# A change to a kernel

A Trainium2 kernel in raw Bass. Each change is traced through the code before it is run; then its result is given, and at the end why.

## The inputs

From the reference program:

~~~python
D_MODEL = 2048
BATCH = 1
SEQ = 256
DEPTH = 1
HEAD_DIM = 64
A_HEADS = 16
A_KV_HEADS = 4
A_WINDOW = 128
A_BLOCK = 128
B_HEADS = 8
B_BLOCK = 256
B_TOPK = 3
B_QCHUNK = 32
C_HEADS = 8
C_LATENT = 128
IDX_HEADS = 8
IDX_DIM = 32
C_TOPK_MAX = 256
C_QCHUNK = 128
REL_BUCKETS = 32
REL_MAX_DIST = 2048
N_ATTN_HEADS = A_HEADS + B_HEADS + C_HEADS
PEER_HEADS = 8
PEER_KEYS = 128
PEER_N = PEER_KEYS * PEER_KEYS
PEER_QDIM = 256
PEER_TOPK = 16
PEER_TCHUNK = 128
EPS = 1e-6
NEG = -1e30
IN_SPLITS = (A_HEADS * HEAD_DIM, A_KV_HEADS * HEAD_DIM, A_KV_HEADS * HEAD_DIM,
             B_HEADS * HEAD_DIM, B_HEADS * HEAD_DIM, B_HEADS * HEAD_DIM,
             C_HEADS * HEAD_DIM, C_LATENT, IDX_HEADS * IDX_DIM, IDX_DIM, IDX_HEADS,
             D_MODEL, D_MODEL, D_MODEL)
IN_COLS = sum(IN_SPLITS)
kernel_name = "hybrid_gated_swa_moba_dsa_peer"
_drawn_inputs = setup_inputs
def setup_inputs(seed: int = 0) -> dict:
    key = jax.random.key(seed)
    ks = jax.random.split(key, 18)
    def nrm(k, shape, scale):
        return jax.random.normal(k, shape, jnp.float32) * scale
    L = DEPTH
    return {
        "x": nrm(ks[0], (BATCH, SEQ, D_MODEL), 1.0),
        "rel_bias": nrm(ks[1], (REL_BUCKETS, N_ATTN_HEADS), 0.5),
        "g_mix": 1.0 + nrm(ks[2], (L, D_MODEL), 0.02),
        "w_in": nrm(ks[3], (L, D_MODEL, IN_COLS), D_MODEL ** -0.5),
        "a_sinks": nrm(ks[4], (L, A_HEADS), 0.5),
        "c_lat_gain": 1.0 + nrm(ks[5], (L, C_LATENT), 0.02),
        "c_w_uk": nrm(ks[6], (L, C_LATENT, C_HEADS, HEAD_DIM), C_LATENT ** -0.5),
        "c_w_uv": nrm(ks[7], (L, C_LATENT, C_HEADS, HEAD_DIM), C_LATENT ** -0.5),
        "w_br_a": nrm(ks[8], (L, A_HEADS * HEAD_DIM, D_MODEL), (A_HEADS * HEAD_DIM) ** -0.5),
        "w_br_b": nrm(ks[9], (L, B_HEADS * HEAD_DIM, D_MODEL), (B_HEADS * HEAD_DIM) ** -0.5),
        "w_br_c": nrm(ks[10], (L, C_HEADS * HEAD_DIM, D_MODEL), (C_HEADS * HEAD_DIM) ** -0.5),
        "w_out": nrm(ks[11], (L, D_MODEL, D_MODEL), D_MODEL ** -0.5),
        "g_ffn": 1.0 + nrm(ks[12], (L, D_MODEL), 0.02),
        "peer_w_q": nrm(ks[13], (L, D_MODEL, PEER_HEADS * PEER_QDIM), D_MODEL ** -0.5),
        "peer_sub_keys": nrm(ks[14], (L, PEER_HEADS, 2, PEER_KEYS, PEER_QDIM // 2), (PEER_QDIM // 2) ** -0.5),
        "peer_u": nrm(ks[15], (L, PEER_N, D_MODEL), D_MODEL ** -0.5),
        "peer_v": nrm(ks[16], (L, PEER_N, D_MODEL), 0.25),
        "g_final": 1.0 + nrm(ks[17], (D_MODEL,), 0.02),
    }
def setup_inputs(seed=0):
    import zlib
    import numpy as np
    out = dict(_drawn_inputs(seed))
    spreads = {}
    factors = {'a_sinks': 23.462, 'c_lat_gain': 5.347, 'g_ffn': 10.319, 'g_final': 7.969}
    for name, (base, spread) in spreads.items():
        noise = np.random.default_rng([zlib.crc32(name.encode()), seed]).standard_normal(out[name].shape)
        drawn = base * np.exp(spread * noise) if base else spread * noise
        out[name] = __import__('jax').numpy.asarray(drawn.astype(out[name].dtype))
    for name, factor in factors.items():
        out[name] = (out[name] * factor).astype(out[name].dtype)
    return out
~~~

## The kernel

This version passes the check below. Parts that the changes do not touch are left out, as marked.

~~~python
import math
from contextlib import ExitStack
import numpy as np
import concourse.bass as bass
from concourse import mybir
F32 = mybir.dt.float32
FR = mybir.dt.float32r
U32 = mybir.dt.uint32
ALU = mybir.AluOpType
ACT = mybir.ActivationFunctionType
AX = mybir.AxisListType
P = 128
# ... lines 13 to 21 left out
PH, PKEYS, PTOP = 8, 128, 16
EPS = 1e-6
NEG = -1e30
SCALE = HD ** -0.5
IDX_SCALE = (IDX_DIM ** -0.5) * (IDX_HEADS ** -0.5)
TAKEN = -3.0e38
# ... lines 28 to 40 left out
NRAW, NHL = 4, 2
# ... lines 42 to 53 left out
V_COLS = V_C + C_HEADS * HD
PICK_STEPS = 13
COMPARED = 9
PICKS = PH * PTOP
GTOK = 4
GROUPS = P // GTOK
# ... lines 60 to 67 stand in the diff
W_INC = 48
RING = 4
NU = NT * PH
RING_U = 8
# ... lines 72 to 84 stand in the diff
        return 3 <= u < PH - 1 and k in (4, 11) or u == PH - 1 and k in (6, 11) or u == 2 and k in (5, 11)
    return k in (2, 7, 12) and (u, k) not in ((8, 2), (11, 12))
def on_pe(u, k):
    return 3 <= u < PH - 1 and k in (0, 3, 6, 9, 12) or u == PH - 1 and k in (0, 3, 5, 8) or u == 2 and k in (9, 12)
def next_dots(n):
    return [m for m in range(n + 1, min(n + 6, len(EARLY))) if not on_pool(*EARLY[m]) and not on_pe(*EARLY[m])][:2]
def dve_dots(u, k):
    return sum(1 for at in EARLY if at <= (u, k) and not on_pool(*at) and not on_pe(*at))
def pe_dots(u, k):
    return sum(1 for at in EARLY if at <= (u, k) and on_pe(*at))
def pool_dots(u, k):
    return sum(1 for at in EARLY if at <= (u, k) and on_pool(*at))
EARLY_DOTS = dve_dots(N_EARLY, 0)
N_FEW = 2 * PTOP
HALVES = [(n, half) for n in range(len(EARLY)) if on_pool(*EARLY[n]) for half in range(2)]
HALF_AT = [next_dots(n)[half] for n, half in HALVES]
assert HALF_AT == sorted(set(HALF_AT))
FREE_AT = [n + (6 if on_pool(*EARLY[n]) else 3.5 if on_pe(*EARLY[n]) else 0) for n in range(len(EARLY))]
def slot_order():
    freed = sorted(range(len(EARLY)), key=lambda n: FREE_AT[n])
    slots = []
    for n in range(len(EARLY)):
# ... lines 107 to 113 left out
FREED, SLOT = slot_order()
def pick_plan():
    order = []
    for u in range(1, NU):
# ... lines 118 to 122 left out
    order.append((NU - 1, PICK_STEPS - 1))
# ... lines 124 to 139 left out
POOL_WORK = sorted([(at, True, n, half) for (n, half), at in zip(HALVES, HALF_AT)] + [(at + 0.5, False, u, 0) for u, at in COMPARED_AT.items()])
# ... lines 141 to 150 left out
def build(nc, x, rel_bias, g_mix, w_in, a_sinks, c_lat_gain, c_w_uk, c_w_uv, w_br_a, w_br_b, w_br_c,
# ... lines 152 to 155 left out
    def at(name, kib, shape, dt=F32):
        return nc.alloc_sbuf_tensor_at(name, shape, dt, offset=base + int(kib * K))
# ... lines 158 to 207 left out
    subk = at("subk", 112, [P, 2 * PH, P])
# ... lines 209 to 215 left out
    sc = at("sc", 160, [P, NU * 2 * PKEYS])
# ... lines 217 to 228 left out
    key_all = at("key_all", 184, [P, 2, NU * PTOP])
    subkT = at("subkT", 192, [P, 2 * PH, P])
    idx_all = at("idx_all", 200, [P, NU * PTOP], U32)
    cw_all = at("cw_all", 201, [P, NU * PTOP])
    tv = at("tv", 202.0625, [P, 2, PTOP])
    ti = at("ti", 202.1875, [P, 2, PTOP], U32)
    ti_f = at("ti_f", 202.6875, [P, 2, PTOP])
    ts = at("ts", 202.4375, [P, PTOP])
    tp = at("tp", 202.5, [P, PTOP], U32)
    thl = at("thl", 202.5625, [P, 2, PTOP], U32)
    pick2 = at("pick2", 202.0625, [P, 3, HD])
# ... lines 240 to 246 stand in the diff
    ntop = at("ntop", 203.6875, [P, 1])
    rsum_u = at("rsum_u", 203.75, [P, 1])
    one_col = at("one_col", 203.875, [P, 1])
    one_root = at("one_root", 205.25, [P, 1])
    part = at("part", 205.4375, [P, NT, NWIDE])
# ... lines 252 to 254 left out
    row_ring = [at(f"row_ring{i}", kib, [P, D]) for i, kib in enumerate(ROW_AT)]
    v_raw = [at(f"v_raw{i}", kib, [P, D]) for i, kib in enumerate(V_AT)]
    v_lo = [at(f"v_lo{i}", kib, [P, D], FR) for i, kib in enumerate(V_AT)]
    v_hi = [at(f"v_hi{i}", kib, [P, D], FR) for i, kib in enumerate(VH_AT)]
    c_hi = [at(f"c_hi{i}", kib, [P, NT, P], FR) for i, kib in enumerate((205.46875, 202.0625, 88, 89))]
    c_lo = [at(f"c_lo{i}", kib, [P, NT, P], FR) for i, kib in enumerate((206.46875, 204, 90, 91))]
    x1f = [at(f"x1f{t}", kib, [P, D]) for t, kib in enumerate((72, 8))]
    gfin = at("gfin", 16, [P, D])
    outst = [at(f"outst{t}", kib, [P, D]) for t, kib in enumerate((128, 168))]
    ps = ctx.enter_context(nc.psum_tensor("ps", [P, 8, 512], F32))
    J, S_BANK, O_BANK, T_BANK, PT_BANK = 0, 2, 4, 5, 6
# ... lines 266 to 350 left out
    ex_ok = sem("ex_ok")
    idx_ok = sem("idx_ok")
# ... lines 353 to 356 left out
    dot_ok = sem("dot_ok")
    nt_ok = sem("nt_ok")
    hp_ok = sem("hp_ok")
    sqd_ok = sem("sqd_ok")
    arg_ok = sem("arg_ok")
    th_ok = sem("th_ok")
# ... lines 363 to 386 left out
    diag_ok = sem("diag_ok")
    sum_dot = sem("sum_dot")
# ... lines 389 to 408 left out
    def span(start, size):
        return slice(start, start + size) if isinstance(start, int) else bass.ds(start, size)
    def wait(eng, s, value):
        if not isinstance(value, int) or value > 0:
            eng.wait_ge(s, value)
    def gate_on(eng, s, value, passed):
        if isinstance(value, int):
            return wait(eng, s, value)
        eng.wait_ge(s, value)
        eng.sem_inc(passed, 1)
    def row_slot(n):
        return n % 2 if n < 12 else n % RING
# ... lines 421 to 426 left out
    def op_done(eng, n):
        if n < LATE_OPS:
            eng.wait_ge(dot_ok, EARLY_DOTS + n + 1)
        else:
            eng.wait_ge(row_ok, n - LATE_OPS + 1)
    def attention_bodies(eng, body):
        for kind, (first, bodies, _) in LOOPS.items():
# ... lines 434 to 449 left out
    def _(sp):
# ... lines 451 to 456 left out
        for n, c in enumerate(FIRST_COLS):
            wait(sp, lo_done, n - NRAW + 1)
            sp.dma_start(raw[:, n % NRAW], w_in_v[:, :, c:c + P]).then_inc(raw_in[n % NRAW], W_INC)
        def body(kind, i, b):
# ... lines 461 to 463 left out
            for j, c in enumerate(cols):
                sp.wait_ge(lo_done, 8 * b + (N_FIRST + j - NRAW + 1))
                sp.dma_start(raw[:, j % NRAW], w_in_v[:, :, span(c, P)]).then_inc(raw_in[j % NRAW], W_INC)
        attention_bodies(sp, body)
        def branch(i):
            for j in range(NRAW):
                sp.wait_ge(lo_done, NRAW * i + (N_BR + j - NRAW + 1))
                for v, k0, k1 in br_v:
                    sp.dma_start(raw[:, j, k0:k1], v[:, :, span(P * NRAW * i + P * j, P)]).then_inc(raw_in[j], W_INC // 3)
        peeled(sp, NK // NRAW, branch)
        def project(i):
            for j in range(NRAW):
                sp.wait_ge(lo_done, NRAW * i + (N_OUT + j - NRAW + 1))
                sp.dma_start(raw_wide[:, j], w_out_v[:, NRAW * j:NRAW * (j + 1), span(WIDE * i, WIDE)]).then_inc(raw_in[j], W_INC)
# ... lines 478 to 501 left out
        sp.wait_ge(idx_ok, NU)
        sp.wait_ge(s2_ev, 2 * PH)
# ... lines 504 to 525 left out
    def _(pool):
# ... lines 527 to 532 left out
        def mask_bias(g):
# ... lines 534 to 537 left out
            nc.gpsimd.tensor_tensor(cbias[:, :, 0:T], bias_st[:, g % 2], m1, ALU.add).then_inc(cb_ok, 1)
            nc.gpsimd.tensor_tensor(cbias[:, :, T:3 * P], bias_st[:, g % 2, :, P:T], m0, ALU.add).then_inc(cb_ok, 1)
# ... lines 540 to 558 left out
        def merge(i):
            for j in range(NRAW):
                m = NRAW * i + j
                wait(pool, m_lo, m - NRAW + 1)
                pool.wait_ge(m_mul, m + 1)
                nc.gpsimd.tensor_tensor(mtmp[:, j % 2, 0], mtmp[:, j % 2, 0], mtmp[:, j % 2, 1], ALU.add).then_inc(m_sum, 1)
                pool.wait_ge(m_sum, 2 * m + 1)
                nc.gpsimd.tensor_tensor(msum[:, j], mtmp[:, j % 2, 0], mtmp[:, j % 2, 2], ALU.add).then_inc(m_sum, 1)
# ... lines 567 to 580 left out
        def resolve(u):
            pool.wait_ge(cmp_ok, u)
            nc.gpsimd.tensor_tensor(pick[:, :, :, :], pick[:, :, :, :], ti_f[:, :, :].unsqueeze(2).to_broadcast([P, 2, PTOP, PTOP]), ALU.mult).then_inc(pk_pool, 1)
            for n, width in enumerate((8, 4, 2)):
                pool.wait_ge(pk_pool, 4 * (u - 1) + n + 1)
                nc.gpsimd.tensor_tensor(pick[:, :, :, 0:width], pick[:, :, :, 0:width], pick[:, :, :, width:2 * width], ALU.add).then_inc(pk_pool, 1)
            pool.wait_ge(pk_pool, 4 * u)
            nc.gpsimd.tensor_tensor(key_all[:, :, PTOP * u:PTOP * u + PTOP].unsqueeze(3), pick[:, :, :, 0:1], pick[:, :, :, 1:2], ALU.add).then_inc(res_ok, 1)
# ... lines 589 to 595 left out
        for n, (u, k) in enumerate(EARLY):
# ... lines 597 to 601 left out
            while work_done < len(POOL_WORK) and POOL_WORK[work_done][0] <= (FREE_AT[freed] if freed >= 0 else freed):
                _, halved, m, half = POOL_WORK[work_done]
# ... lines 604 to 612 left out
            if k == 0:
                pool.wait_ge(idx_ok, u + 1)
            if N_FEW <= n < N_FEW + RING:
                pool.wait_ge(blk_done, N_WQ + 8)
            elif u < 2:
                wait(pool, dot_ok, n - RING + 1)
            elif on_pool(*EARLY[freed]):
                pool.wait_ge(sum_dot, pool_dots(*EARLY[freed]))
            elif on_pe(*EARLY[freed]):
                pool.wait_ge(rt_pe, 4 * pe_dots(*EARLY[freed]))
            else:
                pool.wait_ge(dot_ok, dve_dots(*EARLY[freed]))
            gather(u_ring[:, SLOT[n]], u_tab, u, k).then_inc(u_in[SLOT[n]], 16)
        for _, halved, m, half in POOL_WORK[work_done:]:
# ... lines 627 to 635 stand in the diff
                pool.wait_ge(c_pe, ACT_GROUPS + N_PRE)
            elif n in (14, 15):
                pool.wait_ge(acc_ok, V_FEW)
            else:
                op_done(pool, n - 2 if n < 14 else n - RING)
            gather(row_ring[row_slot(n)][:, :], u_tab if n < LATE_OPS else v_tab, unit, k).then_inc(row_in[row_slot(n)], 16)
    @block.scalar
    def _(act):
# ... lines 644 to 646 left out
        def high(n0, j):
            wait(act, blk_done, n0 + (j - NHL + 1))
# ... lines 649 to 653 left out
        for t in range(NT):
            act.wait_ge(x_in[t], 16)
            wait(act, ssq_ok, t)
            nc.scalar.activation(junk0[:, :], xin[:, t], ACT.Square, accum_out=stat[:, t, 0:1]).then_inc(ssq_ok, 1)
# ... lines 658 to 662 left out
        nc.scalar.activation(bias_rows[:, 0], ps[0:16, 7, 0:384], ACT.Copy, scale=1.0 / SCALE).then_inc(pre_ev, 1)
        nc.scalar.activation(bias_rows[:, 1], ps[0:16, 1, 0:384], ACT.Copy, scale=1.0 / SCALE).then_inc(pre_ev, 1)
# ... lines 665 to 667 left out
        for k in range(NK):
            act.wait_ge(xt_pe, k + 1)
            nc.scalar.activation(act_hi[:, k], ps[:, 2 + k % 4, 0:T], ACT.Copy, scale=gains[:, k:k + 1]).then_inc(xt_hi, 1)
# ... lines 671 to 685 left out
        for n in range(N_FIRST):
# ... lines 687 to 690 left out
            if n in TURNED:
                r = TURNED.index(n)
                wait(act, turn_pe, r - 1)
# ... lines 694 to 713 left out
            if n == 3:
                act.wait_ge(ct_pe, 1)
                nc.scalar.activation(cT[:, :], ps[:, T_BANK, 0:T], ACT.Copy, scale=gains[:, NK:NK + 1]).then_inc(ct_ev, 1)
# ... lines 717 to 727 left out
            if 5 <= n < 11:
                unit = n - 5
                act.wait_ge(lg_pe, unit + 1)
                wait(act, lg_use, unit - 1)
                nc.scalar.activation(relu_st[:, unit % 2], ps[:, S_BANK + unit % 2, :], ACT.Relu, scale=IDX_SCALE).then_inc(lg_ev, 1)
        turned(N_FIRST - 1)
        def body(kind, i, b):
            n0 = 8 * b + N_FIRST
            def gate(j):
                act.wait_ge(blk_done, n0 + (j + 1))
                nc.scalar.activation(gates[:, span(6 * T * b + T * (j - 2), T)], ps[:, J + j % 2, 0:T], ACT.Tanh,
                                     scale=0.5).then_inc(evac_done, 1)
# ... lines 740 to 755 left out
            def probs_t(par):
                act.wait_ge(pt_done, 2 * b + (par + 1))
                wait(act, pv_done, 2 * b + par)
                nc.scalar.activation(pT[:, 0], ps[:, PT_BANK, 0:3 * P], ACT.Copy)
                nc.scalar.activation(pT[:, 1], ps[:, PT_BANK + 1, 0:3 * P], ACT.Copy).then_inc(pt_ev, 1)
            def outs_t(par):
                act.wait_ge(ot_done, 2 * b + (par + 1))
                nc.scalar.activation(yT[:, span(2 * T * b + T * par, T)], ps[:, T_BANK, 0:T], ACT.Copy).then_inc(y_ev, 1)
# ... lines 764 to 794 left out
        def merge(i):
            for j in range(NRAW):
# ... lines 797 to 799 left out
                nc.scalar.activation(mg_hi[:, span(T * m, T)], msum[:, j], ACT.Copy, scale=0.5).then_inc(m_hi, 1)
# ... lines 801 to 809 left out
        for c in range(NWIDE):
# ... lines 811 to 821 left out
            for t in range(NT):
                act.wait_ge(x1_ok, NT * c + t + 1)
                wait(act, sq_ok, 2 * c + t - 1)
                nc.scalar.activation(junk[:, t], x1[:, t, WIDE * c:WIDE * (c + 1)], ACT.Square, accum_out=part[:, t, c:c + 1]).then_inc(sq_ok, 1)
        root(3, 2)
        rows_turned_x(0, NWIDE - 1)
        def exps_of(u):
            act.wait_ge(top_ok, u + 1)
            nc.scalar.activation(ntop[:, :], ts[:, 0:1], ACT.Copy, scale=-1.0).then_inc(nt_ok, 1)
            act.wait_ge(nt_ok, u + 1)
            nc.scalar.activation(cw_all[:, span(PTOP * u, PTOP)], ts[:, :], ACT.Exp, bias=ntop[:, 0:1],
                                 accum_out=tsum[:, u:u + 1]).then_inc(ex_ok, 1)
        def scores_of(u):
            act.wait_ge(s2_ev, min(2 * u + 2, 2 * PH))
# ... lines 836 to 849 stand in the diff
            nc.scalar.activation(qp_st[:, w, 0:P], ps[:, J + w, 0:P], ACT.Copy).then_inc(hq_ev, 1)
        for w in range(2):
            act.wait_ge(hq_pe, 3 + w)
            if w == 0:
                act.wait_ge(r_ok, 1)
            nc.scalar.activation(sc_w[:, w], ps[:, S_BANK + w, 0:PKEYS], ACT.Copy, scale=stat[:, 3, 6:7]).then_inc(hq_ev, 1)
# ... lines 856 to 860 left out
        nc.scalar.activation(h2p[0], xg[:, 0], ACT.Copy, scale=stat[:, 3, 6:7]).then_inc(hp_ok, 1)
        for w in range(2 * PH):
            t0 = 1 if w < 2 else 0
            act.wait_ge(blk_done, N_WQ + w + 1)
            wait(act, s2_pe, w - 1)
            nc.scalar.activation(qp_st[:, w % 2, P * t0:T], ps[:, J + w % 2, P * t0:T], ACT.Copy).then_inc(qp_ev, 1)
            act.wait_ge(s2_pe, w + 1)
            for t in range(t0, NT):
                last = nc.scalar.activation(sc_by_tile[:, t, PKEYS * w:PKEYS * w + PKEYS], ps[:, S_BANK + w % 2, PKEYS * t:PKEYS * t + PKEYS],
                                            ACT.Copy, scale=stat[:, 3, 6 + t:7 + t])
# ... lines 871 to 878 left out
            if w == 7:
                act.wait_ge(ht_ev, 8)
                nc.scalar.activation(xg[:, 1], xg[:, 1], ACT.Copy, scale=stat[:, 3, 7:8]).then_inc(xn2_ok, 1)
            if w == 8:
                squared(0)
            if w == 9:
                nc.scalar.activation(xg[:, 0], xg[:, 0], ACT.Copy, scale=stat[:, 3, 6:7]).then_inc(xn2_ok, 1)
# ... lines 886 to 895 left out
        def sum_of(u, k):
            act.wait_ge(prod_ok, pool_dots(u, k))
            slot = u_ring[:, SLOT[PTOP * u + k]]
            nc.scalar.activation(slot, slot, ACT.Copy, scale=0.5, accum_out=early_dots[:, u, k:k + 1]).then_inc(sum_dot, 1)
        def rows_turned(u, k):
            n = pe_dots(u, k) - 1
            for g in range(4):
                act.wait_ge(rt_pe, 4 * n + g + 1)
                if g == 0:
                    wait(act, mix_pe, n - 1)
# ... lines 906 to 932 left out
        def one_hots(G):
            wait(act, c_pe, G - 1)
# ... lines 935 to 942 left out
            nc.scalar.activation(ones[:, :, G % 2], ones[:, :, G % 2], ACT.Relu, scale=-1.0, bias=one_col[:, :]).then_inc(re_ok, 1)
            act.wait_ge(re_ok, G + 1)
            for m in range(GTOK):
                last = nc.scalar.activation(ones[:, 0, G % 2, m], ones[:, 0, G % 2, m], ACT.Copy,
                                            scale=pickT[:, 2, GTOK * G + m:GTOK * G + m + 1])
            last.then_inc(oh_ok, 1)
        for c, k in EARLY[2 * PTOP:]:
# ... lines 950 to 961 left out
            if (c, k) == (PH - 1, PTOP - 1):
                act.wait_ge(diag_ok, pe_dots(PH, 0))
# ... lines 964 to 974 left out
            if c >= PH and k in (6, 11) and on_pool(c, k - 4) or c < PH and k > 4 and k != PTOP and on_pool(c, k - 5):
                sum_of(c, k - 4 if c >= PH else k - 5)
            if (c, k) in ACT_GROUP_AT:
                one_hots(ACT_GROUP_AT[c, k])
            if DVE_GROUP_AT.get((c, k), 0):
                dve_group_out(DVE_GROUP_AT[c, k] - 1)
# ... lines 981 to 983 left out
        def high_v(b):
# ... lines 985 to 987 left out
            wait(act, acc_ok, b - 1 if b < PKEYS // 2 + NHL else max(b - RING + 1, PKEYS // 2))
# ... lines 989 to 993 left out
        squared(N_EARLY - 1)
        tanh_of(N_EARLY - 1)
# ... lines 996 to 1003 left out
            late_matrices(g)
        act.wait_ge(c_ev, ACT_GROUPS + LATE_GROUPS)
        for b in range(PKEYS):
            t0 = 0 if b else 1
            if b:
# ... lines 1009 to 1017 stand in the diff
                cols = slice(D // 2 * h, D // 2 * (h + 1))
                act.wait_ge(sum_ok, 2 * t + h + 1)
                nc.scalar.activation(outst[t][:, cols], x1f[t][:, cols], ACT.Square, accum_out=stat[:, 4 + t, h:h + 1]).then_inc(ssq_ok, 1)
            root(4 + t, 1)
    @block.vector
    def _(dve):
        def mean_root(q, cols, count, summed=False):
# ... lines 1025 to 1027 left out
            nc.vector.tensor_scalar(s[:, 2:2 + cols], s[:, 0:cols], 1.0 / count, EPS, ALU.mult, ALU.add).then_inc(ve_ok, 1)
            dve.wait_ge(rt_ok, q + 1)
            nc.vector.reciprocal(s[:, 6:6 + cols], s[:, 4:4 + cols])
            dve.drain()
            nc.vector.tensor_tensor(s[:, 4:4 + cols], s[:, 6:6 + cols], s[:, 6:6 + cols], ALU.mult)
            dve.drain()
            nc.vector.tensor_tensor(s[:, 4:4 + cols], s[:, 4:4 + cols], s[:, 2:2 + cols], ALU.mult)
            dve.drain()
            nc.vector.tensor_scalar(s[:, 4:4 + cols], s[:, 4:4 + cols], -0.5, 1.5, ALU.mult, ALU.add)
            dve.drain()
            last = nc.vector.tensor_tensor(s[:, 6:6 + cols], s[:, 6:6 + cols], s[:, 4:4 + cols], ALU.mult)
            if summed:
                last.then_inc(r_ok, 1)
            dve.drain()
# ... lines 1042 to 1046 left out
        for t in range(NT):
            mean_root(t, 1, D)
            nc.vector.tensor_scalar(xin[:, t], xin[:, t], stat[:, t, 6:7], None, ALU.mult).then_inc(xn_ok, 1)
        low(0, 0)
        for k in range(NK):
            dve.wait_ge(xt_hi, k + 1)
            nc.vector.scalar_tensor_tensor(out=act_lo[:, k], in0=ps[:, 2 + k % 4, 0:T], scalar=gains[:, k:k + 1],
                                           in1=act_hi[:, k].bitcast(F32), op0=ALU.mult, op1=ALU.subtract).then_inc(xt_lo, 1)
        low(0, 1)
        def add_logits(unit):
            dve.wait_ge(lg_ev, unit + 1)
            t, heads, width, c0 = (0, range(4 * unit, 4 * unit + 4), P, T) if unit < 2 else (1, range(2 * unit - 4, 2 * unit - 2), T, 0)
            part = score[:, c0:c0 + width]
            for m, h in enumerate(heads):
# ... lines 1061 to 1067 left out
                dve.drain()
        def take8(t):
            part = score[:, 0:T] if t else score[:, T:3 * P]
            nc.vector.max(top8[:, :], part)
            dve.drain()
            nc.vector.match_replace(part, top8[:, :], part, TAKEN)
            dve.drain()
        rounds = [(t, r) for r in range(C_TOPK // 8) for t in range(NT)]
        per_block = {11: rounds[0:3], 12: rounds[3:6], 13: rounds[6:9], 14: rounds[9:12], 15: rounds[12:16]}
        for n in range(N_FIRST):
            if n + 2 <= N_FIRST:
                low(0, n + 2)
            if n == 1:
                mean_root(2, 2, LATENT)
                for t in range(NT):
                    nc.vector.tensor_scalar(clat[:, t], clat[:, t], stat[:, 2, 6 + t:7 + t], None, ALU.mult).then_inc(cn_ok, 1)
# ... lines 1084 to 1093 left out
        nc.vector.tensor_scalar(dsa_mask[:, :], score[:, :], TAKEN / 2, NEG / SCALE, ALU.is_gt, ALU.mult).then_inc(mask_ok, 1)
        def body(kind, i, b):
            n0 = 8 * b + N_FIRST
            def softmax(par):
# ... lines 1098 to 1103 left out
                for hh in range(2):
                    for t in range(NT):
# ... lines 1106 to 1110 left out
                        last = nc.vector.tensor_tensor_reduce(out=probs[:, par, hh, cols], in0=ps[:, S_BANK + hh, cols], in1=bias,
                                                              scale=SCALE, scalar=TAKEN, op0=ALU.add, op1=ALU.max,
                                                              accum_out=smax[:, par, 0, t, hh:hh + 1])
                last.then_inc(s_read, 1)
                dve.drain()
                if kind == "a":
# ... lines 1117 to 1119 left out
                    dve.drain()
                last = nc.vector.tensor_scalar(smax[:, par, 1], smax[:, par, 0], -1.0, None, ALU.mult)
                if kind == "a":
                    dve.drain()
# ... lines 1124 to 1126 left out
            def outputs(par):
                dve.wait_ge(e_done, 2 * b + (par + 1))
                if kind == "a":
                    nc.vector.tensor_tensor(rsum[:, par], rsum[:, par], esink[:, par], ALU.add)
                    dve.drain()
                nc.vector.reciprocal(rsum[:, par], rsum[:, par])
                dve.drain()
                dve.wait_ge(pv_done, 2 * b + (par + 1))
                wait(dve, ot_done, 2 * b + par)
                nc.vector.tensor_tensor(o_st[:, :, :].rearrange("p t (h d) -> p t h d", h=2),
                                        ps[:, O_BANK, 0:2 * P].rearrange("p (t h d) -> p t h d", t=NT, h=2),
                                        rsum[:, par].unsqueeze(3).to_broadcast([P, NT, 2, HD]), ALU.mult).then_inc(o_done, 1)
# ... lines 1139 to 1157 left out
        def merge(i):
            for j in range(NRAW):
                m = NRAW * i + j
                dve.wait_ge(blk_done, m + (N_BR + 1))
                wait(dve, m_sum, 2 * m - 2)
                nc.vector.scalar_tensor_tensor(out=mtmp[:, j % 2, 0:2].rearrange("p g t -> p (g t)"), in0=gates[:, span(3 * T * m, 2 * T)],
                                               scalar=1.0, in1=ps[:, J + j % 2, :], op0=ALU.add, op1=ALU.mult)
                nc.vector.scalar_tensor_tensor(out=mtmp[:, j % 2, 2], in0=gates[:, span(3 * T * m + 2 * T, T)], scalar=1.0,
                                               in1=ps[:, S_BANK + j % 2, 0:T], op0=ALU.add, op1=ALU.mult).then_inc(m_mul, 1)
                low(NRAW * i + N_BR, j + 2)
                dve.wait_ge(m_hi, m + 1)
                nc.vector.scalar_tensor_tensor(out=mg_lo[:, span(T * m, T)], in0=msum[:, j], scalar=0.5,
                                               in1=mg_hi[:, span(T * m, T)].bitcast(F32), op0=ALU.mult, op1=ALU.subtract).then_inc(m_lo, 1)
        peeled(dve, NK // NRAW, merge)
        for c in range(NWIDE):
# ... lines 1173 to 1178 left out
            def gained(t):
                nc.vector.tensor_tensor(xg[:, t, WIDE * c:WIDE * (c + 1)], x1[:, t, WIDE * c:WIDE * (c + 1)], gffn[:, WIDE * c:WIDE * (c + 1)],
                                        ALU.mult).then_inc(xg_ok, 1)
            if not last_one:
                cols = x1[:, :, WIDE * c:WIDE * (c + 1)]
                nc.vector.tensor_tensor(cols, cols, ps[:, 2 * (c % 2):2 * (c % 2) + 2, :], ALU.add).then_inc(x1_ok, NT)
                low(NRAW * c + N_OUT, 5)
                dve.drain()
                for t in range(NT):
                    gained(t)
            else:
                for t in range(NT):
                    cols = x1[:, t, WIDE * c:WIDE * (c + 1)]
                    nc.vector.tensor_tensor(cols, cols, ps[:, 2 * (c % 2) + t, :], ALU.add).then_inc(x1_ok, 1)
                    dve.drain()
# ... lines 1194 to 1197 left out
        dve.drain()
# ... lines 1199 to 1203 left out
        def pick_step(u, step):
# ... lines 1205 to 1210 left out
            dve.drain()
# ... lines 1212 to 1221 left out
            elif step == 3:
                for s in range(2):
                    nc.vector.max_index(ti[:, s, 8:16], tv[:, s, 8:16], sc_r[:, s])
                wait(dve, ex_ok, u)
                nc.vector.tensor_tensor(cand[:, :, :], tv[:, 0].unsqueeze(2).to_broadcast([P, PTOP, PTOP]),
                                        tv[:, 1].unsqueeze(1).to_broadcast([P, PTOP, PTOP]), ALU.add)
# ... lines 1228 to 1246 left out
            elif step == 10:
                nc.vector.tensor_tensor(pick[:, :, :, :], pick[:, :, :, :], ti[:, :, :].unsqueeze(2).to_broadcast([P, 2, PTOP, PTOP]),
                                        ALU.mult)
            elif step == 11:
                nc.vector.tensor_reduce(key_all[:, :, span(PTOP * u, PTOP)], pick[:, :, :, :], AX.X, ALU.add)
            elif step == 12:
                wait(dve, res_ok, u)
                nc.vector.scalar_tensor_tensor(out=idx_all[:, span(PTOP * u, PTOP)], in0=key_all[:, 0, span(PTOP * u, PTOP)],
                                               scalar=float(PKEYS), in1=key_all[:, 1, span(PTOP * u, PTOP)],
                                               op0=ALU.mult, op1=ALU.add).then_inc(idx_ok, 1)
        def dot(u, k):
# ... lines 1258 to 1284 stand in the diff
                                               picks[:, 2, tok + m:tok + m + 1], ALU.is_equal, ALU.mult)
            return last
        def one_hots(keys, rows, picks, tok):
            nc.vector.tensor_tensor(rows, iota_f[:, :].unsqueeze(1).to_broadcast([P, GTOK, P]),
                                    picks[:, 1, tok:tok + GTOK].unsqueeze(2).to_broadcast([P, GTOK, P]), ALU.is_equal)
            return weighted(keys, picks, tok)
        for step in range(PICK_STEPS):
            pick_step(0, step)
        for c, k in EARLY:
            if k == 0 and c % PH == 0:
                dve.wait_ge(hp_ok, c // PH + 1)
            if (c, k) == (2, 0):
                dve.wait_ge(blk_done, N_WQ + 12)
                nc.vector.tensor_scalar(ident_r[:, :], ident[:, :], stat[:, 3, 6:7], None, ALU.mult)
            if PTOP * c + k in HALF_AT:
                dve.sem_inc(beside, 1)
            if not on_pool(c, k) and not on_pe(c, k):
                dot(c, k)
            if on_pe(*EARLY[max(PTOP * c + k - 6, 0)]):
                diagonal(*EARLY[PTOP * c + k - 6])
            if c > 0 and k == (8 if c <= 2 else 0 if c == PH else 7):
                gelu_argument(c - 1)
            if c > 0 and k == (13 if c <= 2 else 1 if c == PH else 12):
                coefficients(c - 1)
            for u, step in PICK_PLAN.get((c, k), ()):
                pick_step(u, step)
            if (c, k) in DVE_GROUP_AT:
                j = DVE_GROUP_AT[c, k]
# ... lines 1313 to 1318 stand in the diff
            dve.wait_ge(vh_ok, b + 1)
            nc.vector.tensor_tensor(v_lo[b % RING][:, :], v_raw[b % RING][:, :], v_hi[hi_slot(b)][:, :].bitcast(F32), ALU.subtract)
        def low_c(b, t0, t1):
            return nc.vector.tensor_tensor(c_lo[hi_slot(b)][:, t0:t1], ct[:, t0:t1, b], c_hi[hi_slot(b)][:, t0:t1].bitcast(F32), ALU.subtract)
        low_v(0)
        dve.wait_ge(ch0_ok, 1)
        low_c(0, 0, 1).then_inc(first_ok, 1)
        dve.wait_ge(pk_ev, 2)
        for g in range(LATE_GROUPS):
            dve.wait_ge(c_pe, ACT_GROUPS + g - 1)
            if g < N_PRE:
                weighted(ones[:, 0, g % 2], pick2, GTOK * g).then_inc(late_oh, 1)
# ... lines 1331 to 1341 stand in the diff
            dve.drain()
            nc.vector.scalar_tensor_tensor(out=x1f[1][:, :], in0=row_ring[slot][:, :], scalar=cw_all[:, PTOP * unit + k:PTOP * unit + k + 1],
                                           in1=x1f[1][:, :], op0=ALU.mult, op1=ALU.add).then_inc(row_ok, 1)
        for b in range(PKEYS):
            if b:
                low_v(b)
# ... lines 1348 to 1358 stand in the diff
        dve.wait_ge(fin_in, 16)
        dve.drain()
        def add_half(t, h):
            cols = slice(D // 2 * h, D // 2 * (h + 1))
            dve.wait_ge(fin_pe, 2 * t + h + 1)
            nc.vector.tensor_tensor(x1f[t][:, cols], x1f[t][:, cols], ps[:, 4 * t + 2 * h:4 * t + 2 * h + 2, :].rearrange("p a b -> p (a b)"),
                                    ALU.add).then_inc(sum_ok, 1)
        def mean_square(t):
            s = stat[:, 4 + t]
            dve.wait_ge(ssq_ok, SSQ[4 + t])
            nc.vector.tensor_scalar(s[:, 3:4], s[:, 0:1], s[:, 1:2], 1.0 / D, ALU.add, ALU.mult)
            dve.drain()
            nc.vector.tensor_scalar(s[:, 2:3], s[:, 3:4], EPS, None, ALU.add).then_inc(ve_ok, 1)
        def inverse_root(t):
# ... lines 1373 to 1375 left out
            dve.drain()
            nc.vector.scalar_tensor_tensor(out=s[:, 4:5], in0=s[:, 6:7], scalar=s[:, 6:7], in1=s[:, 2:3], op0=ALU.mult, op1=ALU.mult)
            dve.drain()
            nc.vector.tensor_scalar(s[:, 4:5], s[:, 4:5], -0.5, 1.5, ALU.mult, ALU.add)
            dve.drain()
            nc.vector.tensor_tensor(s[:, 6:7], s[:, 6:7], s[:, 4:5], ALU.mult)
            dve.drain()
        def out_half(t, h):
            cols = slice(D // 2 * h, D // 2 * (h + 1))
            nc.vector.scalar_tensor_tensor(out=outst[t][:, cols], in0=x1f[t][:, cols], scalar=stat[:, 4 + t, 6:7], in1=gfin[:, cols],
                                           op0=ALU.mult, op1=ALU.mult).then_inc(o_ok, 1)
# ... lines 1387 to 1399 left out
    def _(pe):
# ... lines 1401 to 1403 left out
        def by_column(out_ap, slot, k0, k1, waits=None):
# ... lines 1405 to 1418 left out
        for k in range(NK):
            wait(pe, xt_lo, k - 3)
# ... lines 1421 to 1425 left out
        def logits(unit):
            pe.wait_ge(evac_done, 4)
            wait(pe, lg_ev, unit - 1)
# ... lines 1429 to 1433 left out
        def turn(n):
            r = TURNED.index(n)
            pe.wait_ge(evac_done, n + 1)
            wait(pe, turn_ev, r - 1)
# ... lines 1438 to 1442 left out
        for n in range(N_FIRST):
            pe.wait_ge(lo_done, n + 1)
            wait(pe, evac_done, n - 1)
            bank, slot = ps[:, J + n % 2], n % NHL
            by_column(bank[:, 0:T], slot, 0, NK).then_inc(blk_done, 1)
# ... lines 1448 to 1474 left out
        def body(kind, i, b):
# ... lines 1476 to 1480 left out
            def scores(par):
                pe.wait_ge(evac_done, n0 + (par + 1))
                wait(pe, s_read, 2 * b + par)
# ... lines 1484 to 1490 left out
            def turn_probs(par):
                pe.wait_ge(e_done, 2 * b + (par + 1))
                wait(pe, pt_ev, 2 * b + par)
# ... lines 1494 to 1497 left out
            def values(par):
                pe.wait_ge(pt_ev, 2 * b + (par + 1))
                wait(pe, o_done, 2 * b + par)
# ... lines 1501 to 1507 left out
            def turn_outs(par):
                pe.wait_ge(o_done, 2 * b + (par + 1))
                wait(pe, y_ev, 2 * b + par)
# ... lines 1511 to 1531 left out
        def merge(i):
            for j in range(NRAW):
                pe.wait_ge(lo_done, NRAW * i + (N_BR + j + 1))
                wait(pe, m_mul, NRAW * i + (j - 1))
# ... lines 1536 to 1558 left out
        for c in range(NWIDE):
            wait(pe, x1_ok, NT * (c - 1))
# ... lines 1561 to 1618 left out
        pe.wait_ge(s2_ev, 2 * PH)
        def pe_dot(u, k):
            n, slot = pe_dots(u, k) - 1, SLOT[PTOP * u + k]
            pe.wait_ge(u_in[slot], u_count(PTOP * u + k))
            for g in range(4):
                wait(pe, rt_ev, 4 * n + g - 1)
# ... lines 1625 to 1627 left out
            wait(pe, diag_ok, n - 1)
# ... lines 1629 to 1636 left out
        def turn_picks(tile):
            pe.wait_ge(cw_ok, N_EARLY if tile else PH)
# ... lines 1639 to 1646 left out
        def turn_late_keys():
            pe.wait_ge(idx_ok, NU)
# ... lines 1649 to 1653 left out
        def matrices(G):
            pe.wait_ge(oh_ok, G + 1)
            wait(pe, c_ev, G - 1)
# ... lines 1657 to 1659 left out
        def dve_matrices(j):
            pe.wait_ge(od_ok, j + 1)
            wait(pe, dc_ev, j - 1)
# ... lines 1663 to 1735 left out
~~~

## The check

Each version is built for the chip and then run in the instruction-level simulator with its race detector on. The run must end, and the outputs must be finite and agree with the reference within bounds. A version can fail by a data race, a semaphore race, a deadlock, NaN or inf, wrong values, a read of memory that it has not written, or a refusal by the build. The simulator fills memory that was never written with NaN and refuses most reads of bytes that still belong to an earlier tile.

## Change 1, to the kernel above

~~~diff
--- before.py
+++ after.py
@@ -60,8 +60,8 @@
 WQ_AT = (0, 16, 64, 80, 32, 48, 0, 16)
 WQ_TURN = tuple(WQ_AT[:u + 1].count(kib) for u, kib in enumerate(WQ_AT))
 ACT_GROUP_AT = {at: n for n, at in enumerate([(8, k) for k in (3, 4, 6, 8, 10, 12, 14)] + [(9, k) for k in (1, 4, 6, 9, 11, 14)]
-                                             + [(10, k) for k in (0, 3, 5, 8, 11, 13)] + [(11, k) for k in (0, 3, 5, 8, 11)])}
-DVE_GROUP_AT = {at: n for n, at in enumerate([(9, k) for k in (3, 8, 13)] + [(10, k) for k in (3, 8, 13)] + [(11, k) for k in (3, 8)])}
+                                             + [(10, k) for k in (0, 3, 5, 8, 11, 13)] + [(11, k) for k in (0, 3, 5, 8)])}
+DVE_GROUP_AT = {at: n for n, at in enumerate([(9, k) for k in (3, 8, 13)] + [(10, k) for k in (3, 8, 13)] + [(11, k) for k in (1, 3, 6)])}
 ACT_GROUPS, DVE_GROUPS = len(ACT_GROUP_AT), len(DVE_GROUP_AT)
 N_PRE = 12
 KEYS_AT = {156 + 8 * g // 3: g for g in range(N_PRE)}
@@ -72,13 +72,18 @@
 N_EARLY = 12
 N_LATE = NU - N_EARLY
 LATE_GROUPS = PTOP * (N_EARLY - PH) // GTOK
-LATE_OPS = N_LATE * PTOP
+MOVED = 4
+LATE = [(N_EARLY - 1, k) for k in range(PTOP - MOVED, PTOP)] + [(u, k) for u in range(N_EARLY, NU) for k in range(PTOP)]
+LATE_OPS = len(LATE)
+COEF_PARTS = ([(u, 0, PTOP) for u in range(N_EARLY - 1)] + [(N_EARLY - 1, 0, PTOP - MOVED), (N_EARLY - 1, PTOP - MOVED, PTOP)]
+              + [(u, 0, PTOP) for u in range(N_EARLY, NU)])
+LATE_PART = {MOVED + PTOP * m - 1: N_EARLY + m for m in range(N_LATE + 1)}
 V_FEW = 16
 OPS_AT = {b: [] for b in range(PKEYS)}
 for n in range(2 * LATE_OPS):
-    b = n + n // 3 if n < 12 else n + 4 - max(n - LATE_OPS, 0) // 10
+    b = n + n // 3 if n < 12 else 17 + (n - 12) * 108 // (2 * LATE_OPS - 12)
     OPS_AT[b].append(n)
-EARLY = [(u, k) for u in range(N_EARLY) for k in range(PTOP)]
+EARLY = [(u, k) for u in range(N_EARLY) for k in range(PTOP) if (u, k) not in LATE]
 STEPS_BY_UNIT = {0: 17, 1: 14, 2: 14, 3: 22, 4: 22, 5: 22, 6: 22, 7: 22, 8: 10, 9: 0, 10: 0, 11: 0}
 def on_pool(u, k):
     if u < PH:
@@ -240,7 +245,8 @@
     pre = [at(f"pre{i}", kib, [P, 4, GTOK, PKEYS]) for i, kib in enumerate((192, 152, 128))]
     early_dots = at("early_dots", 186, [P, N_EARLY, PTOP])
     late_dots = at("late_dots", 203.125, [P, 2, PTOP])
-    dots = [early_dots[:, u] if u < N_EARLY else late_dots[:, u % 2] for u in range(NU)]
+    part_dots = [(early_dots[:, u] if n < N_EARLY else late_dots[:, u % 2])[:, k0:k1] for n, (u, k0, k1) in enumerate(COEF_PARTS)]
+    exp_late = at("exp_late", 203.0625, [P, MOVED])
     gel = at("gel", 203.25, [P, 2, PTOP])
     coef = at("coef", 203.375, [P, 2, PTOP])
     tsum = at("tsum", 203.625, [P, NU])
@@ -627,9 +633,7 @@
             products(m, half)
         pool.wait_ge(prod_ok, pool_dots(N_EARLY, 0))
         for n in range(2 * LATE_OPS):
-            unit, k = N_EARLY + n // PTOP % N_LATE, n % PTOP
-            if k == 0:
-                pool.wait_ge(idx_ok, unit + 1)
+            unit, k = LATE[n % LATE_OPS]
             if n == 0:
                 pool.wait_ge(idx_ok, NU)
             elif n == 1:
@@ -836,14 +840,16 @@
             wait(act, top_ok, u)
             nc.scalar.activation(sc_w[:, :, :], sc[:, span(2 * PKEYS * u, 2 * PKEYS)].rearrange("p (s k) -> p s k", s=2),
                                  ACT.Copy).then_inc(sw_ok, 1)
-        def squared(u):
-            act.wait_ge(dot_ok, dve_dots(u, PTOP) if u < N_EARLY else EARLY_DOTS + PTOP * (u - N_EARLY + 1))
-            wait(act, sum_dot, pool_dots(u, PTOP) if u < N_EARLY else 0)
-            wait(act, diag_ok, pe_dots(u, PTOP) if u < N_EARLY else 0)
-            nc.scalar.activation(gel[:, 0], dots[u], ACT.Square, scale=2.0 * math.sqrt(0.044715)).then_inc(sqd_ok, 1)
-        def tanh_of(u):
-            act.wait_ge(arg_ok, u + 1)
-            nc.scalar.activation(gel[:, 1], gel[:, 0], ACT.Tanh, scale=2.0 * math.sqrt(2.0 / math.pi)).then_inc(th_ok, 1)
+        def squared(n):
+            u, k0, k1 = COEF_PARTS[n]
+            act.wait_ge(dot_ok, dve_dots(u, PTOP) if n < N_EARLY else EARLY_DOTS + MOVED + PTOP * (n - N_EARLY))
+            wait(act, sum_dot, pool_dots(u, PTOP) if n < N_EARLY else 0)
+            wait(act, diag_ok, pe_dots(u, PTOP) if n < N_EARLY else 0)
+            nc.scalar.activation(gel[:, 0, k0:k1], part_dots[n], ACT.Square, scale=2.0 * math.sqrt(0.044715)).then_inc(sqd_ok, 1)
+        def tanh_of(n):
+            _, k0, k1 = COEF_PARTS[n]
+            act.wait_ge(arg_ok, n + 1)
+            nc.scalar.activation(gel[:, 1, k0:k1], gel[:, 0, k0:k1], ACT.Tanh, scale=2.0 * math.sqrt(2.0 / math.pi)).then_inc(th_ok, 1)
         sc_by_tile = sc[:, :].rearrange("p (t r) -> p t r", t=NT)
         for w in range(2):
             act.wait_ge(hq_pe, w + 1)
@@ -1009,9 +1015,9 @@
                 high_v(b)
             nc.scalar.activation(c_hi[hi_slot(b)][:, t0:NT], ct[:, t0:NT, b], ACT.Copy).then_inc(ch_ok, 1)
             for n in OPS_AT[b - 1] if b else ():
-                if n < LATE_OPS and n % PTOP == PTOP - 1:
-                    squared(N_EARLY + n // PTOP)
-                    tanh_of(N_EARLY + n // PTOP)
+                if n in LATE_PART:
+                    squared(LATE_PART[n])
+                    tanh_of(LATE_PART[n])
         nc.scalar.activation(one_root[:, :], one_col[:, :], ACT.Sqrt)
         for t in range(NT):
             for h in range(2):
@@ -1258,27 +1264,34 @@
             slot = SLOT[PTOP * u + k]
             dve.wait_ge(u_in[slot], u_count(PTOP * u + k))
             nc.vector.tensor_tensor_reduce(out=u_ring[:, slot], in0=u_ring[:, slot], in1=h2p[u // PH], scale=0.5, scalar=0.0,
-                                           op0=ALU.mult, op1=ALU.add, accum_out=dots[u][:, k:k + 1]).then_inc(dot_ok, 1)
+                                           op0=ALU.mult, op1=ALU.add, accum_out=early_dots[:, u, k:k + 1]).then_inc(dot_ok, 1)
         def diagonal(u, k):
             n = pe_dots(u, k) - 1
             dve.wait_ge(mix_pe, n + 1)
             nc.vector.tensor_tensor_reduce(out=diag_st[:, n % 2], in0=ident_r[:, :], in1=ps[:, 2 + n % 2, 0:P], scale=0.5, scalar=0.0,
                                            op0=ALU.mult, op1=ALU.add, accum_out=early_dots[:, u, k:k + 1]).then_inc(diag_ok, 1)
-        def gelu_argument(u):
-            par = u % 2
-            dve.wait_ge(sqd_ok, u + 1)
-            nc.vector.scalar_tensor_tensor(out=gel[:, 0], in0=gel[:, 0], scalar=1.0, in1=dots[u],
+        def gelu_argument(n):
+            _, k0, k1 = COEF_PARTS[n]
+            dve.wait_ge(sqd_ok, n + 1)
+            nc.vector.scalar_tensor_tensor(out=gel[:, 0, k0:k1], in0=gel[:, 0, k0:k1], scalar=1.0, in1=part_dots[n],
                                            op0=ALU.add, op1=ALU.mult).then_inc(arg_ok, 1)
-        def coefficients(u):
-            par = u % 2
+        def coefficients(n):
+            u, k0, k1 = COEF_PARTS[n]
+            par = n % 2
             dve.wait_ge(ex_ok, u + 1)
             nc.vector.reciprocal(rsum_u[:, :], tsum[:, u:u + 1])
-            dve.wait_ge(th_ok, u + 1)
-            nc.vector.scalar_tensor_tensor(out=coef[:, par], in0=gel[:, 1], scalar=1.0, in1=dots[u], op0=ALU.add, op1=ALU.mult)
+            dve.wait_ge(th_ok, n + 1)
+            nc.vector.scalar_tensor_tensor(out=coef[:, par, k0:k1], in0=gel[:, 1, k0:k1], scalar=1.0, in1=part_dots[n], op0=ALU.add, op1=ALU.mult)
             dve.drain()
-            w = cw_all[:, span(PTOP * u, PTOP)]
-            nc.vector.scalar_tensor_tensor(out=w, in0=w, scalar=rsum_u[:, 0:1], in1=coef[:, par],
+            w = cw_all[:, PTOP * u + k0:PTOP * u + k1]
+            nc.vector.scalar_tensor_tensor(out=w, in0=exp_late[:, :] if n == N_EARLY else w, scalar=rsum_u[:, 0:1], in1=coef[:, par, k0:k1],
                                            op0=ALU.mult, op1=ALU.mult).then_inc(cw_ok, 1)
+        def late_picks_kept():
+            w = cw_all[:, PTOP * N_EARLY - MOVED:PTOP * N_EARLY]
+            dve.wait_ge(ex_ok, N_EARLY)
+            nc.vector.tensor_copy(exp_late[:, :], w)
+            dve.drain()
+            nc.vector.memset(w, 0.0)
         def weighted(keys, picks, tok):
             for m in range(GTOK):
                 last = nc.vector.tensor_scalar(keys[:, m], iota_f[:, :], picks[:, 0, tok + m:tok + m + 1],
@@ -1313,6 +1326,7 @@
                 dve.wait_ge(pk_ev, 1)
                 wait(dve, dc_pe, j - 1)
                 one_hots(ones_d[:, 0, j % 2], ones_d[:, 1, j % 2], pickT, GTOK * (ACT_GROUPS + j)).then_inc(od_ok, 1)
+        late_picks_kept()
         gelu_argument(N_EARLY - 1)
         coefficients(N_EARLY - 1)
         def low_v(b):
@@ -1331,11 +1345,11 @@
             else:
                 one_hots(ones[:, 0, g % 2], ones[:, 1, g % 2], pick2, GTOK * g).then_inc(late_oh, 1)
         def late_op(n):
-            slot, unit, k = row_slot(n), N_EARLY + n // PTOP % N_LATE, n % PTOP
+            slot, (unit, k) = row_slot(n), LATE[n % LATE_OPS]
             dve.wait_ge(row_in[slot], 16 * row_count(n))
             if n < LATE_OPS:
                 nc.vector.tensor_tensor_reduce(out=row_ring[slot][:, :], in0=row_ring[slot][:, :], in1=xg[:, 1], scale=0.5, scalar=0.0,
-                                               op0=ALU.mult, op1=ALU.add, accum_out=dots[unit][:, k:k + 1]).then_inc(dot_ok, 1)
+                                               op0=ALU.mult, op1=ALU.add, accum_out=late_dots[:, unit % 2, k:k + 1]).then_inc(dot_ok, 1)
                 return
             if n == LATE_OPS:
                 dve.wait_ge(res_in[1], 16)
@@ -1348,11 +1362,11 @@
             dve.wait_ge(ch_ok, b + 1)
             low_c(b, 0 if b else 1, NT).then_inc(vl_ok, 1)
             for n in OPS_AT[b - 2] if b > 1 else ():
-                if n < LATE_OPS and n % PTOP == PTOP - 1:
-                    coefficients(N_EARLY + n // PTOP)
+                if n in LATE_PART:
+                    coefficients(LATE_PART[n])
             for n in OPS_AT[b - 1] if b else ():
-                if n < LATE_OPS and n % PTOP == PTOP - 1:
-                    gelu_argument(N_EARLY + n // PTOP)
+                if n in LATE_PART:
+                    gelu_argument(LATE_PART[n])
             for n in OPS_AT[b]:
                 late_op(n)
         dve.wait_ge(res_in[0], 16)
~~~

### Trace

1. Hunks in order.
- Group tables: ACT groups lose (11,11). DVE groups at unit 11 become k = 1, 3, 6.
- Constants: `MOVED`, `LATE`, `COEF_PARTS`, `LATE_PART`, a new `OPS_AT` spacing, and `EARLY` without the pairs in `LATE`.
- Buffers: `part_dots`, and `exp_late` at 203.0625 KiB.
- Pool late loop: `LATE[n % LATE_OPS]`, with the per-unit `idx_ok` wait removed.
- ACT `squared`/`tanh_of`: by part, touching `gel`, `dot_ok`, `sqd_ok`, `arg_ok`, `th_ok`.
- ACT tail: `LATE_PART` replaces the modulo test.
- DVE: `dot`, `gelu_argument`, `coefficients`, new `late_picks_kept`, its call, `late_op`, and the tail loop.

2. Constants. NT = 2, so NU = 16 and N_LATE = 4. `LATE` is (11,12)..(11,15) plus units 12 to 15, which gives 68 entries. `EARLY` has 192 - 4 = 188 entries, the last being (11,11). Only the tail is cut, so `EARLY[PTOP*c+k]` indexing holds. `COEF_PARTS` has 17 entries: 0..10 are whole units, 11 is (11,0,12), 12 is (11,12,16), 13..16 are units 12..15. `LATE_PART` is {3:12, 19:13, 35:14, 51:15, 67:16}.

3. Groups. ACT has 7+6+6+4 = 23 and DVE 9, total 32 = `GROUPS` (128/4). DVE tokens run from 92 to 127. `ones_d` parity waits `dc_pe` at j - 1: j = 7 at (11,3) needs six DVE groups multiplied, whose outputs were scheduled from earlier positions. The PE order is in omitted lines. The counts close.

4. Does anything keyed to EARLY positions point past 187? `KEYS_AT` ends at 156 + 88//3 = 185. The last Pool dot is (11,7), n = 183, because (11,12) is excluded; its `next_dots` are 184 and 185, both present. Its ACT sum, at k = 11, is still reached. These close.

5. `exp_late` bytes. `c_hi[1]` is 2*128*4 = 1024 bytes from 202.0625, ending exactly at 203.0625. `exp_late` takes 16 bytes, and `late_dots` starts at 203.125. No printed tensor overlaps; some allocations are omitted.

6. Late dots. `late_op(0)` writes `late_dots[:, 1, 12]`, and n = 3 writes column 15. Part 12 reads `late_dots[:, 11 % 2][:, 12:16]`, the same bytes. `squared(12)` waits for `EARLY_DOTS + 4`; part 13 waits for +20, after op 19. Unit 13 reuses parity 1 only from n = 20, at b = 17 + 8*108//124 = 23, while `coefficients(12)` falls at b = 6. No overwrite comes early.

7. Pool late loop. n = 0 already waits `idx_ok` for NU, which covers the removed per-unit waits. Spacing: n = 12 and 13 fall at b = 17, n = 14 at 18, n = 135 at 17 + 123*108//124 = 124, inside 128. n = 14 needs `acc_ok` 16, which earlier `b` steps can feed. Value rows start at n = 68, b = 65, after part 12's weights. In order.

8. `late_picks_kept`. It waits `ex_ok` 12, copies columns 188..191, drains, then clears them. `coefficients(11)` drains again before its `cw_ok` increment, so PE would see zeros there. `coefficients(12)` rewrites the columns only after `dve.wait_ge(pk_ev, 2)`. Nothing wrong by itself.

9. Which iterations did the shortened `EARLY` remove on DVE? The loop is `for c, k in EARLY:`, and it carries more than dots:
`if c > 0 and k == (8 if c <= 2 else 0 if c == PH else 7): gelu_argument(c - 1)`
`if c > 0 and k == (13 if c <= 2 else 1 if c == PH else 12): coefficients(c - 1)`.
- First trips: c = 1 at k = 13 issues coefficients(0); c = 2 at 13 issues 1; c = 3 at 12 issues 2.
- Middle: c = 8 at k = 1 issues 7; c = 9 at 12 issues 8; c = 10 at 12 issues 9.
- Last: c = 11 needs k = 12 to issue coefficients(10). (11,12) is now in `LATE`, hence not in `EARLY`. k stops at 11.
So `gelu_argument(10)` runs at (11,7), but `coefficients(10)` does not run in the loop.

10. Is it issued elsewhere? After the loop the code is `late_picks_kept()`, `gelu_argument(N_EARLY - 1)`, `coefficients(N_EARLY - 1)`, that is, part 11 only. The tail calls `coefficients(LATE_PART[n])` for parts 12..16 only. The DVE loop body is printed through its end. Part 10 is issued nowhere.

11. Consequence for `cw_ok`. The increments before the tail are parts 0..9, ten of them, and part 11, making 11. PE has `pe.wait_ge(cw_ok, N_EARLY if tile else PH)` in `turn_picks(tile)`: tile 1 needs 12. The twelfth could come from `coefficients(12)`, which sits in the b loop at b = 6. Before that loop DVE executes `dve.wait_ge(pk_ev, 2)`, which guards `weighted(..., pick2, ...)`, the turned picks of tile 1.
The line that raises `pk_ev` is omitted, but `pick2` is filled from PE's tile 1 transpose. PE therefore waits for DVE's twelfth `cw_ok`, and DVE waits for the result of that PE transpose.

12. Can another engine break the cycle? The printed increments of `cw_ok` come only from `coefficients`, on DVE. DVE's stream reaches `pk_ev` before the tail loop, and each engine's waits are taken in program order on its stream. ACT can do `squared(11)` and `tanh_of(11)`, since `arg_ok` reaches 12, so it stops later, on `c_pe` or `c_ev` work. Pool stops by n = 1 or 2: its `c_pe` count includes late groups that PE never reaches.

13. Could wrong values or a race be met first? Unit 10's `cw_all` columns would remain bare exponentials, but PE never turns them, so no output is formed from them. `tanh_of(11)` overwrites `gel[:, 1]` with no read of part 10 pending, and `arg_ok` orders it. No race in the printed lines precedes the stop.

14. Weighing. The missing `coefficients(10)` does not depend on schedule and leaves `cw_ok` at 11 against a wait of 12. The remaining places close or rest on omitted lines. The forecast is a hang between PE's tile 1 turn and DVE's `pk_ev` wait.

Verdict before the run: it deadlocks (chance of passing: 4 in 100).

### Result

The version deadlocked.

~~~text
DeadlockException: Deadlock detected!
simulate(): machine quiescent with 11 timeline(s) still parked — deadlock:
  Core 0: PE waits for DVE, DVE waits for ACT, ACT waits for PE.
  The program has branches, so an instruction said to be still to come may never run.
  Core 0: PE is stuck at I-13721 (Matmult, kernel.py:1656): cw_ok (Sem209) is 11 and must be >= 12. DVE I-7301 (TensorScalarPtr, kernel.py:1287) would add 1, but comes 96 instructions after I-7174, where DVE is stuck; 4 more instructions would add to it.
  Core 0: DVE is stuck at I-7174 (EventSemaphore, just before kernel.py:1297): pk_ev (Sem212) is 1 and must be >= 2. ACT I-4645 (Activation, kernel.py:920) would add 1, but comes 1 instruction after I-4644, where ACT is stuck.
  Core 0: ACT is stuck at I-4644 (Activation, kernel.py:920): pk_pe (Sem211) is 1 and must be >= 2. PE I-13722 (Matmult, kernel.py:1656) would add 1, but comes 1 instruction after I-13721, where PE is stuck.
  Core 0: PL is stuck at I-2110 (RegisterMove, just before kernel.py:577): c_pe (Sem235) is 23 and must be >= 35. PE I-13734 (Matmult, kernel.py:1689) would add 1, but comes 11 instructions after I-13721, where PE is stuck; 15 more instructions would add to i
~~~

## Trying a fix

Steps 9 to 11 found it: the shortened `EARLY` never reaches (11, 12), so `coefficients(10)` is missing. That leaves PE's `cw_ok` at 11 against 12, DVE's `pk_ev` and ACT's `pk_pe` at 1 against 2, and Pool's `c_pe` at 23 against 35.

~~~diff
--- before.py
+++ after.py
@@ -1318,5 +1318,5 @@
             if c > 0 and k == (8 if c <= 2 else 0 if c == PH else 7):
                 gelu_argument(c - 1)
-            if c > 0 and k == (13 if c <= 2 else 1 if c == PH else 12):
+            if c > 0 and k == (13 if c <= 2 else 1 if c == PH else PTOP - MOVED - 1 if c == N_EARLY - 1 else 12):
                 coefficients(c - 1)
             for u, step in PICK_PLAN.get((c, k), ()):
~~~

Part 10 now falls at (11, 11), giving twelve `cw_ok` before `pk_ev`. Part 11 already passed `th_ok` 12, so `tanh_of(10)` is issued. `gelu_argument(11)` comes after the new read of `gel[:, 1]`, so `tanh_of(11)` cannot overwrite it early. The late rows, not yet run, and the bytes of `exp_late`, beside left-out allocations, remain the risk; their printed counts close. Chance of passing: 82 in 100.

The patched version passed the check.

The passing run confirms that a twelfth `cw_ok` before DVE's `pk_ev` wait opens the ring, and that the late rows and `exp_late`, the risks named in the forecast, hold in the simulator; no chip ran it. The patch cures the fault: unit 10's coefficients are formed again. No part of the change is given up, and the printed code shows no other place to mend.

## Why change 1 failed

The code decides the case: an issue point keyed to a loop position is gone once the position is removed. Before the change `EARLY` still held (11, 12), where the DVE loop issues `coefficients(c - 1)` for c = 11.

A chip would hang too (not run); the Trainium skill's page on debugging hangs names an unsatisfiable set of semaphore waits as one usual cause.

The trace in hindsight. The forecast was right, by the right cause; steps 9 to 11 decided it.

Step 12 is false in "so it stops later, on `c_pe` or `c_ev` work": ACT is parked on `pk_pe` and belongs to the ring itself. Step 14 leaves ACT out of its hang "between PE's tile 1 turn and DVE's `pk_ev` wait"; the message's ring has three engines.

Step 11 inferred the source of `pk_ev` from left-out lines; the message confirms that ACT raises it after PE. Step 12's Pool stop also leaned on left-out lines, and the message's `c_pe` wait bears it out. Step 3's left-out PE order and step 5's omitted allocations proved harmless in the patched version's simulator run.

To carry over. When a change shortens a list that a loop walks, check every action in that loop that fires at a fixed position, not just the list's main use, and recount the increments that a later wait needs.
